# A change to a kernel

A Trainium2 kernel in raw Bass. Each change is traced through the code before it is run; then its result is given, and at the end why.

## The inputs

From the reference program:

~~~python
D_MODEL = 1024
BATCH = 1
SEQ = 512
DEPTH = 2
N_EVEN = (DEPTH + 1) // 2
N_ODD = DEPTH // 2
EPS = 1e-6
ROPE_THETA = 10000.0
NEG_INF = -1e30
TINY = 1e-30
FORCE_SCORE = 1e9
Q_BLOCK = 128
S5_WIDTH = D_MODEL // 2
S5_GROUP = 16
S5_GROUPS = S5_WIDTH // S5_GROUP
S5_STATE = 64
DT_MIN = 1e-3
DT_MAX = 1e-1
MLA_HEADS = 4
MLA_NOPE = 128
MLA_ROPE = 64
MLA_V = 128
MLA_WIDTH = MLA_HEADS * MLA_V
MLA_KV_RANK = D_MODEL // 4
MLA_Q_RANK = 3 * MLA_KV_RANK
EVEN_SPLITS = (S5_WIDTH, S5_WIDTH, MLA_Q_RANK, MLA_KV_RANK, MLA_ROPE, MLA_WIDTH)
EVEN_IN = sum(EVEN_SPLITS)
EVEN_MIX = S5_WIDTH + MLA_WIDTH
NSA_HEADS = 8
NSA_GROUPS = 2
NSA_REP = NSA_HEADS // NSA_GROUPS
NSA_DIM = 128
NSA_WIDTH = NSA_HEADS * NSA_DIM
NSA_KV = NSA_GROUPS * NSA_DIM
CMP_LEN = 32
CMP_STRIDE = 16
CMP_HIDDEN = 256
SEL_BLOCK = 64
SEL_TOP = 16
SEL_Q_CHUNK = 32
WINDOW = 512
ODD_SPLITS = (NSA_WIDTH, NSA_KV, NSA_KV, NSA_KV, NSA_KV, NSA_KV, NSA_KV, 3 * NSA_HEADS, NSA_WIDTH)
~~~

The reference program's inputs, by name, type and shape:

~~~text
x: float32 [1, 512, 1024]
c: float32 [1, 1024]
positions: int32 [1, 512]
pre_norm_g: float32 [2, 1024]
post_norm_g: float32 [2, 1024]
w_ada: float32 [2, 1024, 3072]
b_ada: float32 [2, 3072]
ev_w_in: float32 [1, 1024, 2624]
ev_lam_re: float32 [1, 32, 64]
ev_lam_im: float32 [1, 32, 64]
ev_log_dt: float32 [1, 32]
ev_b_re: float32 [1, 32, 64, 16]
ev_b_im: float32 [1, 32, 64, 16]
ev_c_re: float32 [1, 32, 16, 64]
ev_c_im: float32 [1, 32, 16, 64]
ev_d_skip: float32 [1, 32, 16]
ev_w_glu: float32 [1, 512, 512]
ev_b_glu: float32 [1, 512]
ev_q_norm_g: float32 [1, 768]
ev_kv_norm_g: float32 [1, 256]
ev_w_uq: float32 [1, 768, 768]
ev_w_ukv: float32 [1, 256, 1024]
ev_w_out: float32 [1, 1024, 1024]
od_w_in: float32 [1, 1024, 3608]
od_cmp_k_pe: float32 [1, 32, 128]
od_cmp_k_w1: float32 [1, 4096, 256]
od_cmp_k_w2: float32 [1, 256, 128]
od_cmp_v_pe: float32 [1, 32, 128]
od_cmp_v_w1: float32 [1, 4096, 256]
od_cmp_v_w2: float32 [1, 256, 128]
od_w_out: float32 [1, 1024, 1024]
~~~

## The kernel

This version passes the check below. Parts that the changes do not touch are left out, as marked.

~~~python
import concourse.bass as bass
from concourse import mybir
from contextlib import ExitStack
import math
import numpy as np
F32 = mybir.dt.float32
F32R = mybir.dt.float32r
I32 = mybir.dt.int32
ALU = mybir.AluOpType
ACT = mybir.ActivationFunctionType
AX = mybir.AxisListType
P = 128
S = 512
NT = S // P
D = 1024
KD = D // P
EPS = 1e-6
TINY = 1e-30
NEG = -1e30
W5 = 512
NG, NH, NP_ = 32, 16, 64
L = 8
NC = S // L
TAPS = L + 1
MH, NOPE, RO, MV = 4, 128, 64, 128
QR, KVR = 768, 256
EV_CQ, EV_KPE, EV_ZB = 2 * W5, 2 * W5 + QR + KVR, 2 * W5 + QR + KVR + RO
MSCALE = (NOPE + RO) ** -0.5
HN, GN, REP, DN = 8, 2, 4, 128
NW = HN * DN
OD_KC, OD_VC, OD_KS, OD_VS, OD_KW, OD_VW = (NW + i * GN * DN for i in range(6))
OD_GATE = NW + 6 * GN * DN
OD_Z = OD_GATE + 3 * HN
NSCALE = DN ** -0.5
CL, CS, CH = 32, 16, 256
NCMP = (S - CL) // CS + 1
SLOT = 2048
RING = 4
R0 = 4
C_GELU = math.sqrt(2.0 / math.pi)
PI_SAFE = 3.1415925
MAGIC = 12582912.0
TWO_PI = 2 * math.pi
PI_A = 6.28125
PI_B = float(np.float32(TWO_PI - 6.28125))
PI_C = TWO_PI - PI_A - PI_B
V_C, V_PRE, V_BADA, V_POST, V_QN, V_KVN, V_BGLU, V_DSK, V_N = 0, 8, 24, 72, 88, 94, 96, 100, 104
SEMS = """c_loaded half_ready col_done out_half w_loaded0 w_loaded1 w_loaded2 w_loaded3 vec_loaded const_loaded pos_loaded x_loaded lam_loaded
s5_loaded small_w_loaded ident_ready masks_ready pool_chain dve_chain act_chain colT_done col_ready sc_ready
mod_done mod_ready ssq_done msq_done rstd_ready xn_ready xT_done hT_act tab_abs tab_sin tab_cos
lam_exp lam_red lam_sin pw_ready stT_done st_act CT_done C_act BB_done B_ready GT_done GT_act
Kc_done Kc_act T_zero T_stored W1_ready G_ready
pj_done pj_act th_act z_pool u_stored u_back V_done z_dve zero_ready
Xs_ready Y_done Y_act YT_done y_skip y_sq y_arg y_tanh y_gelu glu_done glu_act ya_ready
cq_msq cq_rstd cq_scaled cqT_done cqT_act q_done q_act kv_done kv_act rope_done
s_done s_max s_exp s_scaled pt_done pt_act pt_dve o_dve out_done out_sq out_msq out_rstd out_gpg gpg_done gpg_ready
out_res kc_ready hid_done hid_tanh hid_sq hid_arg hid_ready cmp_done cmp_act cmp_rope cs_done cs_sub cs_exp cs_scaled
cpt_done cpt_act gate_act gate_ready stored v_act rope1 hT_dve pv_done mrow_act mcol_done macc_done kz_ready hidT_done hidT_act gT_done pad_ready rot_ready r8_ready wo_used w1_used w_hi w_lo mix_hi mix_lo h_hi h_lo gate_w""".split()
def build_trunk(nc, t):
    with ExitStack() as ctx:
        def sb(name, shape, dt=F32):
            return ctx.enter_context(nc.sbuf_tensor(name, shape, dt))
        sem = {n: ctx.enter_context(nc.semaphore(n)) for n in SEMS}
        bank = [ctx.enter_context(nc.psum_tensor(f"bank{i}", [P, 512], F32)) for i in range(8)]
        ident = sb("ident", [P, P])
        swap = sb("swap", [P, P])
        identb = sb("identb", [P, P], mybir.dt.bfloat16)
        cmaskb = sb("cmaskb", [P, P], mybir.dt.bfloat16)
        cmpmask = sb("cmpmask", [P, NT, NCMP])
        valid = sb("valid", [P, NT])
# ... lines 71 to 88 left out
        def sb_split(name, shape):
            full = sb(name, shape)
            return full, nc.alloc_sbuf_tensor_at(name + "_r", shape, F32R, offset=nc.sbuf_base - 4 * int(np.prod(shape[1:])))
# ... lines 92 to 107 left out
        ARENA = oMA + 512
        arena = sb("arena", [P, ARENA])
        arena0 = nc.sbuf_base - 4 * ARENA
        def at_r(name, off, *shape):
            return nc.alloc_sbuf_tensor_at(name, [P, *shape], F32R, offset=arena0 + 4 * off)
        def at(off, *shape):
            n = int(np.prod(shape))
            assert off + n <= ARENA, (off + n, ARENA)
            v = arena[:, off:off + n]
            if len(shape) == 2:
                v = v.rearrange("p (a b) -> p a b", a=shape[0])
            if len(shape) == 3:
                v = v.rearrange("p (a b c) -> p a b c", a=shape[0], b=shape[1])
            return v
        W1 = at(oW1, NG, TAPS * NH)
        GT = at(oGT, NG, P)
# ... lines 124 to 126 left out
        TP = at(oT, NG, P)
        NPW = 2 * TAPS + 2 * L + 2 * L + 3
# ... lines 129 to 131 left out
        BA, BB = at(oH + 1696, NG, NH), at(oH + 2208, NG, NH)
        Bb, iBb = at(oH + 2720, NG, NH), at(oH + 3232, NG, NH)
        C1, C2 = at(oH + 3744, NG, NH), at(oH + 4256, NG, NH)
        CN = Gc[0].rearrange("p a b -> p (a b)")[:, 0:512].rearrange("p (a b) -> p a b", a=4)
        U = at(oH, NG, NC)
# ... lines 137 to 164 left out
        vs, vw = at(8192, NT, GN * DN), at(9216, NT, GN * DN)
        R = [at(10240, CL, GN, NCMP), at(10240 + 1984, CL, GN, NCMP)]
# ... lines 167 to 169 left out
        NB = GN * NCMP
        hidT = [at(19424, 2, NB), at(19548, 2, NB)]
        kcT, kct = at(19920, GN, NCMP), at(19982, 2, NB)
        hid, hsq = [at(20592 + 256 * b, 2, P) for b in range(2)], [at(21104 + 256 * b, 2, P) for b in range(2)]
        vc = at(20106, GN, DN)
        gates = at(20362, NT, 3 * HN)
        cstat = at(20458, 4, 16)
        gT = at(21616, S)
        Pm1, PT1 = at(20592, 3, S), at(22128, 2, S)
        rt1, th1 = at(23152, 2, S), at(24176, 2, S)
        mix1 = at(25200, KD, S)
        xn1 = at(14336, NT, D)
        hlo1, hlo1r = mix1, at_r("hlo1_r", 25200, KD, S)
        mixr = [at_r("mix0_r", oGT, KD, S), hlo1r]
        w_high = [l0sr, at_r("w_high_r", 29296, SLOT)]
        sqj = at(oROT, 2, S)
        otmp1 = at(2048, 2, D)
        def cols(w, r0, nk, c0, c1):
            return w[r0:r0 + nk * P, c0:c1].rearrange("(k p) n -> p k n", p=P)
        ev_in, od_in = t["ev_w_in"][0], t["od_w_in"][0]
        loads = []
        def use(key, pieces, shape):
            loads.append((key, pieces, shape))
        def ada(l, j0, j1):
            for j in range(j0, j1):
                use(("ada", l, j), [(slice(0, 256), cols(t["w_ada"][l], 0, KD, 256 * j, 256 * j + 256))], (KD, 256))
        def colchunks(key, w, c0, n, r0=0, nk=KD, j0=0):
            for j in range(n // 256):
                use((key, j0 + j), [(slice(0, 256), cols(w, r0, nk, c0 + 256 * j, c0 + 256 * j + 256))], (nk, 256))
# ... lines 199 to 227 left out
            for j in range(4):
                use(("w1", b, j), [(slice(0, CH), cols(w1, 1024 * j, 8, 0, CH))], (8, CH))
        colchunks("z", od_in, OD_Z, 1024)
        colchunks("wout1", t["od_w_out"][0], 0, 1024)
        order = {key: n for n, (key, _, _) in enumerate(loads)}
        npieces = [len(p) for _, p, _ in loads]
        def loaded_count(n):
            return 16 * sum(npieces[m] for m in range(n % RING, n + 1, RING))
        def slot(key):
            n = order[key]
            nk, w = loads[n][2]
            return ring[:, n % RING, 0:nk * w].rearrange("p (k n) -> p k n", k=nk)
        SPLIT = [key for key, _, _ in loads if key[0] in ("wout0", "kc", "vc", "ks", "vs", "kw", "vw", "q", "z", "wout1")]
        sorder = {key: n for n, key in enumerate(SPLIT)}
        def hi(key):
            nk, w = loads[order[key]][2]
            return w_high[sorder[key] % 2][:, 0:nk * w].rearrange("p (k n) -> p k n", k=nk)
        def lo(key):
            nk, w = loads[order[key]][2]
            return ringr[:, order[key] % RING, 0:nk * w].rearrange("p (k n) -> p k n", k=nk)
        def split_high(act, a, key):
            n = sorder[key]
            w_ready(act, key)
            if n >= 2:
                name, count = last_use(SPLIT[n - 2])
                act.wait_ge(sem[name], count)
            a.copy(hi(key), slot(key)).then_inc(sem["w_hi"], 1)
        def split_low(dve, v, key):
            dve.wait_ge(sem["w_hi"], sorder[key] + 1)
            v.tensor_tensor(lo(key), slot(key), hi(key).bitcast(F32), ALU.subtract).then_inc(sem["w_lo"], 1)
        def next_split(n):
            if n == 0 or PJ1[n] == ("gate",) or PJ1[n][-1] % 2:
                return None
            key = weights1(PJ1[n])
            if PJ1[n - 1] != ("gate",) and weights1(PJ1[n - 1]) == key or key in (("q", 3), ("z", 0)):
                return None
            return SPLIT[sorder[key] + 1]
        def w_ready(eng, key):
            eng.wait_ge(sem[f"w_loaded{order[key] % RING}"], loaded_count(order[key]))
        scr_u = nc.dram_tensor("scr_u", (NG, NH, L, NC), F32, kind="Internal").ap()
        SB, TB, OB = [3, 4, 5], [6, 7], [1, 2]
        ssx, msx, rsx = st1[:, 0:4], st1[:, 4:8], st1[:, 8:12]
        ssq_c, msq_c, rst_c = st1[:, 12:28], st1[:, 28:36], st1[:, 36:44]
        sso, mso, rso = st1[:, 44:52], st1[:, 52:56], st1[:, 56:60]
        dtc = st1[0:32, 60:61]
        xin = t["x"][0].rearrange("(i p) d -> p i d", p=P)
        out = t["out"][0].rearrange("(i p) d -> i p d", p=P)
# ... lines 275 to 281 left out
        PJ1 = ([("cmp", kv, g) for kv in range(2) for g in range(GN)]
               + [x for br in range(2) for x in [("k", br, g) for g in range(GN)] + [("v", br, i) for i in range(NT)]]
               + [("q", f) for f in range(HN)] + [("gate",)] + [("z", f) for f in range(HN)])
        NJ0 = len(PJ0)
        QT = [("uqn", 0), ("uqn", 1), ("uqp", 0), ("uqn", 2), ("uqn", 3), ("uqp", 1)]
        def weights1(tile):
            kind = tile[0]
            if kind == "cmp":
                return (("kc", "vc")[tile[1]], 0)
            if kind == "k":
                return (("ks", "kw")[tile[1]], 0)
            if kind == "v":
                return (("vs", "vw")[tile[1]], 0)
            return (kind, tile[1] // 2)
# ... lines 296 to 317 left out
        def _(sp):
# ... lines 319 to 322 left out
            for n, (key, pieces, (nk, w)) in enumerate(loads):
# ... lines 324 to 326 left out
                for where, src in pieces:
                    sp.dma_start(slot(key)[:, :, where], src).then_inc(sem[f"w_loaded{n % RING}"], 16)
                if n == RING - 1:
                    sp.dma_start(xr[:], xin).then_inc(sem["x_loaded"], 16)
# ... lines 331 to 333 left out
            for i in range(NT):
                sp.wait_ge(sem["out_res"], 2 * (NT + i + 1))
                sp.dma_start(out[i], xr[:, i, :]).then_inc(sem["stored"], 16)
            sp.wait_ge(sem["stored"], 16 * NT)
        @block.gpsimd
        def _(pool):
            g = nc.gpsimd
            chain = [0]
            def link(ins):
                chain[0] += 1
                ins.then_inc(sem["pool_chain"], 1)
                pool.wait_ge(sem["pool_chain"], chain[0])
# ... lines 346 to 367 left out
            def rstd(l):
                for i in range(NT):
                    pool.wait_ge(sem["msq_done"], NT * l + i + 1)
                    g.tensor_tensor(rsx[:, i:i + 1], msx[:, i:i + 1], neghalf[:, 0:1], ALU.pow).then_inc(sem["rstd_ready"], 1)
            def residual(l):
                for i in range(NT):
                    pool.wait_ge(sem["out_msq"], NT * l + i + 1)
                    g.tensor_tensor(rso[:, i:i + 1], mso[:, i:i + 1], neghalf[:, 0:1], ALU.pow).then_inc(sem["out_rstd"], 1)
                    pool.wait_ge(sem["out_gpg"], 2 * (NT * l + i) + 1)
                    if l == 0 and i == 0:
                        pool.wait_ge(sem["x_loaded"], 32)
                    g.tensor_tensor(xr[:, i, 0:512], xr[:, i, 0:512], (otmp, otmp1)[l][:, i % 2, 0:512], ALU.add).then_inc(sem["out_res"], 1)
# ... lines 380 to 388 left out
            def silu2(z, tanh, n, first, f0=0):
                for f in range(f0, f0 + n):
                    pool.wait_ge(sem["th_act"], first + f - f0 + 1)
                    link(g.tensor_scalar(tanh[:, f % 2, :], tanh[:, f % 2, :], 1.0, None, ALU.add))
                    g.tensor_tensor(z[:, f, :], z[:, f, :], tanh[:, f % 2, :], ALU.mult).then_inc(sem["z_pool"], 1)
# ... lines 394 to 398 left out
            g.memset(vc, 0.0).then_inc(sem["pad_ready"], 1)
            pool.wait_ge(sem["hid_done"], 2)
            g.memset(PcT.rearrange("p h n -> p (h n)"), 0.0).then_inc(sem["pad_ready"], 1)
# ... lines 402 to 404 left out
        def _(act):
            a = nc.scalar
            chain = [0]
            def link(ins):
                chain[0] += 1
                ins.then_inc(sem["act_chain"], 1)
                act.wait_ge(sem["act_chain"], chain[0])
            X = lambda n: small[0:32, NPW + n, :]
# ... lines 413 to 445 left out
            def squares(l):
                for i in range(NT):
                    if l == 0 and i == 0:
                        act.wait_ge(sem["x_loaded"], 16)
                    if l == 1:
                        act.wait_ge(sem["out_res"], 2 * (i + 1))
                        act.wait_ge(sem["out_sq"], 2 * NT)
                        if i:
                            act.wait_ge(sem["ssq_done"], NT + i)
                    a.activation((hT[:, 2 * i:2 * i + 2, :] if l == 0 else sqj).rearrange("p k n -> p (k n)"), xr[:, i, :], ACT.Square, accum_out=ssx[:, i:i + 1]).then_inc(sem["ssq_done"], 1)
            def sines(n, sin_out, cos_out, sgn, r_ap, abs_ap):
                act.wait_ge(sem["tab_abs"], n + 1)
                a.activation(sin_out, r_ap, ACT.Sin, scale=sgn).then_inc(sem["tab_sin"], 1)
                a.activation(cos_out, abs_ap, ACT.Sin, scale=-1.0, bias=halfpi[:]).then_inc(sem["tab_cos"], 1)
            squares(0)
            def mod_rows(d0, d1):
                for d in range(d0, d1):
                    act.wait_ge(sem["mod_done"], 2 * d + 2)
                    if d >= 2:
                        act.wait_ge(sem["mcol_done"], d - 1)
                    a.copy(mrow[0:1, d % 2, :], bank[7 * (d % 2)][0:1, :]).then_inc(sem["mrow_act"], 1)
# ... lines 467 to 489 left out
            def hT_tiles(l):
                act.wait_ge(sem["mod_ready"], 3 + 3 * l)
                for k in range(0, KD, 2):
                    act.wait_ge(sem["xT_done"], KD * l + k + 1)
                    a.activation((hT, hlo1)[l][:, k, :], bank[k % 4][:, :], ACT.Identity, bias=mod[:, l, k:k + 1],
                                 scale=pre[:, l, k:k + 1]).then_inc(sem["hT_act"], 1)
                    if l == 1:
                        act.wait_ge(sem["hT_act"], 4 + k // 2 + 1)
                        a.copy(hTr[:, k, :], hlo1[:, k, :]).then_inc(sem["h_hi"], 1)
                        act.wait_ge(sem["hT_dve"], 4 + k // 2 + 1)
                        a.copy(hTr[:, k + 1, :], hlo1[:, k + 1, :]).then_inc(sem["h_hi"], 1)
            hT_tiles(0)
            def pj_wait(n):
                act.wait_ge(sem["pj_done"], n + 1)
            def z_tile(n, b, z, tanh, f, zn):
                pj_wait(n)
                if zn >= 2:
                    act.wait_ge(sem["z_pool"], zn - 1)
                link(a.copy(z[:, f, :], b[:, :]))
                a.activation(tanh[:, zn % 2, :], b[:, :], ACT.Tanh, scale=0.5).then_inc(sem["th_act"], 1)
            thj = th[:, 0, 0:256]
            def G_transposed(b0):
                for b in range(b0, b0 + 4):
                    act.wait_ge(sem["GT_done"], b + 1)
                    a.copy(GT[:, 4 * b:4 * b + 4, :].rearrange("p g n -> p (g n)"), bank[4 + b % 4][:, :]).then_inc(sem["GT_act"], 1)
# ... lines 515 to 528 left out
            for n, tile in enumerate(PJ0):
# ... lines 530 to 551 left out
                elif tile[0] == "kpe":
                    pj_wait(n)
                    a.copy(kpT, bank[n % 4][:, :]).then_inc(sem["pj_act"], 1)
                    act.wait_ge(sem["u_stored"], 64)
                    act.wait_ge(sem["r8_ready"], 1)
                    for s in range(L):
                        act.dma_start(U[NH * s:NH * s + NH, :, :], scr_u[:, :, s, :].rearrange("g h c -> h g c")).then_inc(sem["u_back"], 16)
# ... lines 559 to 577 left out
            for n in range(6):
                if n % 3 < 2:
                    act.wait_ge(sem["q_done"], n + 1)
                    a.copy(qnT[:, 2 * (n // 3) + n % 3, :], bank[n % 4][:, :]).then_inc(sem["q_act"], 1)
            for n in range(8):
                act.wait_ge(sem["kv_done"], n + 1)
                dst = knT[:, n, :] if n < 4 else vM[:, n - 4, :]
                a.copy(dst, bank[4 + n % 4][:, :]).then_inc(sem["kv_act"], 1)
            for f in range(4):
                act.wait_ge(sem["glu_done"], f + 1)
                a.activation(y2[:, f, :], bank[f][:, :], ACT.Tanh, scale=0.25, bias=hbg[:, f:f + 1]).then_inc(sem["glu_act"], 1)
            def mix_high(l, f, mix):
                if l == 0 and f < 4:
                    act.wait_ge(sem["ya_ready"], f + 1)
                else:
                    act.wait_ge(sem["o_dve"], f - 3 if l == 0 else MH + f + 1)
                a.copy(hTr[:, f, :], mix[:, f, :]).then_inc(sem["mix_hi"], 1)
            def attend(l, units, n0, Pb, PTb, nP, mix):
                N, per = len(units), len(units) // (MH, HN)[l]
                for n in range(N + 6):
# ... lines 598 to 610 left out
                    if 0 <= m < N and m % 2 == 0:
                        w = P * (units[m][1] + 1)
                        act.wait_ge(sem["pt_done"], n0 + m + 1)
                        if m >= 2:
                            act.wait_ge(sem["pv_done"], n0 + m - 1)
                        a.copy(PTb[:, m % 2, 0:w], bank[TB[m % 2]][:, 0:w]).then_inc(sem["pt_act"], 1)
            act.wait_ge(sem["rope_done"], 3)
            split_high(act, a, SPLIT[0])
# ... lines 619 to 621 left out
            def y_squares(l):
                for e in range(2):
                    for i in range(NT):
                        if e == 0:
                            act.wait_ge(sem["out_half"], l + 1)
                        else:
                            act.wait_ge(sem["out_done"], NT * l + i + 1)
                        n = NT * e + i
                        if n:
                            act.wait_ge(sem["out_sq"], 2 * NT * l + n)
                        a.activation(sqj[:, 0, :], bank[2 * i + e][:, :], ACT.Square, accum_out=sso[:, n:n + 1]).then_inc(sem["out_sq"], 1)
            y_squares(0)
            squares(1)
            for j in range(2):
                act.wait_ge(sem["gpg_done"], 3 + j)
                a.copy(gpg[:, 512 * j:512 * j + 512], bank[6 + j][:, :]).then_inc(sem["gpg_ready"], 1)
            act.wait_ge(sem["xn_ready"], 2 * NT)
            act.dma_start(th1[:, 0, :].bitcast(I32), t["positions"].to_broadcast([P, S])).then_inc(sem["pos_loaded"], 16)
            split_high(act, a, SPLIT[5])
            a.copy(wgate_hi[:], wgate[:]).then_inc(sem["gate_w"], 1)
            hT_tiles(1)
            sines(1, tabN[:, 1, :], tabN[:, 0, :], cst[:, 2:3], rt1[:, 0, :], rt1[:, 1, :])
            n0 = NJ0
            def hidden():
                for b in range(2):
                    src = bank[4 + b][0:NB, 0:CH].rearrange("p (e n) -> p e n", e=2)
                    if b == 1:
                        split_high(act, a, ("z", 0))
                        split_high(act, a, ("z", 1))
                    act.wait_ge(sem["hid_done"], b + 1)
                    a.copy(hid[b][0:NB], src).then_inc(sem["hid_sq"], 1)
                    a.activation(hsq[b][0:NB], src, ACT.Square).then_inc(sem["hid_sq"], 1)
                for b in range(2):
                    act.wait_ge(sem["hid_arg"], b + 1)
                    a.activation(hsq[b][0:NB], hsq[b][0:NB], ACT.Tanh, scale=C_GELU).then_inc(sem["hid_tanh"], 1)
            for n, tile in enumerate(PJ1):
                kind, b = tile[0], bank[n % 4]
                if next_split(n) and tile != ("z", 4):
                    split_high(act, a, next_split(n))
                if tile == ("z", 0):
                    hidden()
                if tile == ("z", 4):
                    for b2 in range(2):
                        act.wait_ge(sem["hidT_done"], b2 + 1)
                        a.copy(hidT[b2], bank[6 + b2][:, 0:P].rearrange("p (e n) -> p e n", e=2)[:, :, 0:NB]).then_inc(sem["hidT_act"], 1)
                    split_high(act, a, next_split(n))
                    act.wait_ge(sem["cmp_done"], 2)
                    act.wait_ge(sem["pad_ready"], 1)
                    a.mul(vc[0:NCMP].rearrange("p g n -> p (g n)"), bank[5][0:NCMP, 0:GN * DN], 0.5).then_inc(sem["cmp_act"], 1)
                if tile == ("z", 6):
                    for g in range(GN):
                        act.wait_ge(sem["cs_sub"], g + 1)
                        pc = Pc[g].rearrange("p a n -> p (a n)")
# ... lines 675 to 677 left out
                if kind == "v":
                    a.copy((vs, vw)[tile[1]][:, tile[2], :], b[:, 0:256]).then_inc(sem["v_act"], 1)
                elif kind == "gate":
                    a.activation(gT[0:3 * HN], b[0:3 * HN, :], ACT.Tanh, scale=0.5).then_inc(sem["gate_act"], 1)
                elif kind == "z":
                    z_tile(n0 + n, b, zT, th1, tile[1], 8 + tile[1])
            split_high(act, a, ("wout1", 1))
            act.wait_ge(sem["pad_ready"], 2)
            for h in range(HN):
                act.wait_ge(sem["cpt_done"], h + 1)
                a.copy(PcT[0:NCMP, h, :], bank[h % 2][0:NCMP, :]).then_inc(sem["cpt_act"], 1)
            attend(1, U1, N0, Pm1, PT1, 3, mix1)
            for j in range(2, 4):
# ... lines 691 to 693 left out
        def _(dve):
            v = nc.vector
            chain = [0]
            def link(ins):
                chain[0] += 1
                ins.then_inc(sem["dve_chain"], 1)
                dve.wait_ge(sem["dve_chain"], chain[0])
            X = lambda n: small[0:32, NPW + n, :]
# ... lines 702 to 708 left out
            def reduce_angle(k, r, ang, absr):
                link(v.tensor_scalar(k, ang, 1.0 / TWO_PI, MAGIC, ALU.mult, ALU.add))
                link(v.tensor_scalar(k, k, MAGIC, None, ALU.subtract))
                link(v.scalar_tensor_tensor(r, k, -PI_A, ang, ALU.mult, ALU.add))
                link(v.scalar_tensor_tensor(r, k, -PI_B, r, ALU.mult, ALU.add))
                link(v.scalar_tensor_tensor(r, k, -PI_C, r, ALU.mult, ALU.add))
                link(v.tensor_scalar(r, r, PI_SAFE, -PI_SAFE, ALU.min, ALU.max))
                return v.scalar_tensor_tensor(absr, r, -1.0, r, ALU.mult, ALU.max)
# ... lines 717 to 723 left out
            def mean_squares(l):
                for i in range(NT):
                    dve.wait_ge(sem["ssq_done"], NT * l + i + 1)
                    v.tensor_scalar(msx[:, i:i + 1], ssx[:, i:i + 1], 1.0 / D, EPS, ALU.mult, ALU.add).then_inc(sem["msq_done"], 1)
            def normalise(l, dst):
                for i in range(NT):
                    dve.wait_ge(sem["rstd_ready"], NT * l + i + 1)
                    v.tensor_scalar(dst[:, i, :], xr[:, i, :], rsx[:, i:i + 1], None, ALU.mult).then_inc(sem["xn_ready"], 1)
            tt = [at(oD + 2048 + 256 * q, 4, NP_) for q in range(4)]
            def cmul(o_re, o_im, a_re, a_im, b_re, b_im, n, last=False):
# ... lines 734 to 738 left out
                link(v.tensor_tensor(T3, a_im, b_re, ALU.mult))
                v.tensor_tensor(o_re, T0, T1, ALU.subtract).then_inc(sem["dve_chain"], 1)
                chain[0] += 1
                ins = v.tensor_tensor(o_im, T2, T3, ALU.add)
# ... lines 743 to 746 left out
            def sm(a0, n):
                return small[0:32, a0:a0 + n, :]
            def one(a0, n):
                return small[0:32, a0:a0 + 1, :].to_broadcast([32, n, NP_])
# ... lines 751 to 775 left out
            def square():
                cmul(sm(w_re, 1), sm(w_im, 1), sm(w_re, 1), sm(w_im, 1), sm(w_re, 1), sm(w_im, 1), 1)
# ... lines 778 to 797 left out
            def scales(l):
                v.scalar_tensor_tensor(pre[:, l, :], mod[:, l, KD:2 * KD], 1.0, col[:, V_PRE + KD * l:V_PRE + KD * l + KD], ALU.add, ALU.mult).then_inc(sem["mod_ready"], 1)
                v.tensor_tensor(gcol[:, l, :], mod[:, l, 2 * KD:], col[:, V_POST + KD * l:V_POST + KD * l + KD], ALU.mult).then_inc(sem["mod_ready"], 1)
            def modulation0():
                dve.wait_ge(sem["mcol_done"], 6)
                v.tensor_tensor(mod[:, 0, :], bank[1][:, 0:24], col[:, V_BADA:V_BADA + 24], ALU.add).then_inc(sem["mod_ready"], 1)
                dve.wait_ge(sem["mod_ready"], 1)
                scales(0)
# ... lines 806 to 818 left out
                    ins.then_inc(sem["macc_done"], 1)
            def modulation1():
                dve.wait_ge(sem["pj_act"], evac0[-1])
                v.tensor_tensor(mod[:, 1, :], m1raw[:], col[:, V_BADA + 24:V_BADA + 48], ALU.add).then_inc(sem["mod_ready"], 1)
                dve.wait_ge(sem["mod_ready"], 4)
                scales(1)
            modulation0()
            def hT_tiles(l):
                dve.wait_ge(sem["mod_ready"], 3 + 3 * l)
                for k in range(1, KD, 2):
                    dve.wait_ge(sem["xT_done"], KD * l + k + 1)
                    v.tensor_scalar((hT, hlo1)[l][:, k, :], bank[k % 4][:, :], pre[:, l, k:k + 1], mod[:, l, k:k + 1], ALU.mult, ALU.add).then_inc(sem["hT_dve"], 1)
                    if l == 1:
                        for k2 in (k - 1, k):
                            h_low(k2)
            def h_low(k):
                dve.wait_ge(sem["h_hi"], k + 1)
                v.tensor_tensor(hlo1r[:, k, :], hlo1[:, k, :], hTr[:, k, :].bitcast(F32), ALU.subtract).then_inc(sem["h_lo"], 1)
# ... lines 837 to 849 left out
            def powers(base, n, qq, rev):
                a_ = st[:, base:base + n, 8 * qq:8 * qq + 8]
                if rev:
                    a_ = a_[:, ::-1, :]
                return a_.rearrange("p t g -> p g t").unsqueeze(3).to_broadcast([P, 8, n, NH])
            def per_tap(m, n, qq):
                return m[:, 8 * qq:8 * qq + 8, :].unsqueeze(2).to_broadcast([P, 8, n, NH])
# ... lines 857 to 878 left out
                def co(base):
                    return st[:, base:base + L, gs].rearrange("p a g -> p g a").unsqueeze(3).to_broadcast([P, 16, L, L])
                def fi_(base):
                    return st[:, base:base + L, gs].rearrange("p b g -> p g b").unsqueeze(2).to_broadcast([P, 16, L, L])
# ... lines 883 to 891 left out
            v.tensor_scalar(rots[0:64], rots[0:64], -1.0, None, ALU.mult).then_inc(sem["rot_ready"], 1)
# ... lines 893 to 895 left out
            v.memset(r8b[:, :, 0:1], 0.0).then_inc(sem["r8_ready"], 1)
            dve.wait_ge(sem["r8_ready"], 1)
            dve.wait_ge(sem["rot_ready"], 1)
# ... lines 899 to 939 left out
            def rope(dst, x, cos, sin, q, tmp, scalar=1.0):
                A, B = tmp
                link(v.scalar_tensor_tensor(A, x, scalar, cos, ALU.mult, ALU.mult))
                for b0 in range(0, P, 2 * q):
                    lo, hi = slice(b0, b0 + q), slice(b0 + q, b0 + 2 * q)
                    link(v.scalar_tensor_tensor(B[lo], x[hi], scalar, sin[hi], ALU.mult, ALU.mult))
                    link(v.scalar_tensor_tensor(B[hi], x[lo], scalar, sin[lo], ALU.mult, ALU.mult))
                return v.tensor_tensor(dst, A, B, ALU.add)
# ... lines 948 to 951 left out
            v.tensor_copy(kz[64:128], kpT[64:128]).then_inc(sem["kz_ready"], 1)
            v.memset(kz[0:64], 0.0).then_inc(sem["kz_ready"], 1)
            dve.wait_ge(sem["kz_ready"], 1)
            v.memset(kpT[64:128], 0.0).then_inc(sem["kz_ready"], 1)
            for j in range(2):
                dve.wait_ge(sem["q_done"], 3 * j + 3)
# ... lines 958 to 966 left out
            def mix_low(l, f, mix):
                dve.wait_ge(sem["mix_hi"], 8 * l + f + 1)
                v.tensor_tensor(mixr[l][:, f, :], mix[:, f, :], hTr[:, f, :].bitcast(F32), ALU.subtract).then_inc(sem["mix_lo"], 1)
            def attend(l, units, n0, Pb, PTb, nP, heads, mix, z, gated):
                N, per = len(units), len(units) // heads
                f0 = (4, 0)[l]
                for n in range(N + 6):
# ... lines 974 to 993 left out
                    if 0 <= m < N and m % 2 == 1:
                        w = P * (units[m][1] + 1)
                        dve.wait_ge(sem["pt_done"], n0 + m + 1)
                        if m >= 2:
                            dve.wait_ge(sem["pv_done"], n0 + m - 1)
                        v.tensor_copy(PTb[:, m % 2, 0:w], bank[TB[m % 2]][:, 0:w]).then_inc(sem["pt_dve"], 1)
                    m = n - 4
                    if 0 <= m < N and (m + 1) % per == 0:
                        h = m // per
                        dve.wait_ge(sem["pv_done"], n0 + m + 1)
                        v.scalar_tensor_tensor(mix[:, f0 + h, :], bank[OB[h % 2]][:, :], 0.5, z[:, h, :], ALU.mult, ALU.mult).then_inc(sem["o_dve"], 1)
            dve.wait_ge(sem["z_pool"], 8)
# ... lines 1006 to 1029 left out
            hT_tiles(1)
            dve.wait_ge(sem["gate_w"], 1)
            v.tensor_tensor(wgater[:], wgate[:], wgate_hi[:].bitcast(F32), ALU.subtract).then_inc(sem["gate_w"], 1)
            dve.wait_ge(sem["pos_loaded"], 32)
            ang = th1[:, 0, :]
            link(v.tensor_copy(rt1[:, 1, :], ang.bitcast(I32)))
            link(v.tensor_scalar(ang, rt1[:, 1, :], cst[:, 0:1], None, ALU.mult))
            reduce_angle(rt1[:, 1, :], rt1[:, 0, :], ang, rt1[:, 1, :]).then_inc(sem["tab_abs"], 1)
            dve.wait_ge(sem["tab_cos"], 2)
            link(v.tensor_scalar(tabN[:, 2:4, :].rearrange("p a n -> p (a n)"), tabN[:, 0:2, :].rearrange("p a n -> p (a n)"), NSCALE, None, ALU.mult))
            n0 = len(PJ0)
            rt = (rt1[:, 0, :], rt1[:, 1, :])
            for n, tile in enumerate(PJ1):
                kind, b = tile[0], bank[n % 4]
                if kind != "z" and next_split(n):
                    split_low(dve, v, next_split(n))
                if kind in ("cmp", "k", "q"):
                    dve.wait_ge(sem["pj_done"], n0 + n + 1)
                if kind == "cmp":
                    kv, gg = tile[1:]
                    for e in range(2):
                        ins = v.tensor_tensor(R[kv][:, CS * e:CS * e + CS, gg, :],
                                              b[:, CS * e:CS * e + CS * NCMP].rearrange("p (n l) -> p l n", l=CS),
                                              peT[:, CL * kv + CS * e:CL * kv + CS * e + CS].unsqueeze(2).to_broadcast([P, CS, NCMP]), ALU.add)
                        ins.then_inc(sem["kc_ready"], 1)
                elif kind == "k":
                    rope((ksT, kwT)[tile[1]][:, tile[2], :], b[:, :], tabN[:, 2, :], tabN[:, 3, :], 64, rt).then_inc(sem["rope1"], 1)
                    dve.wait_ge(sem["rope1"], sum(x[0] in ("k", "q") for x in PJ1[:n + 1]))
                elif kind == "q":
                    rope(qT[:, tile[1], :], b[:, :], tabN[:, 0, :], tabN[:, 1, :], 64, rt).then_inc(sem["rope1"], 1)
                    dve.wait_ge(sem["rope1"], sum(x[0] in ("k", "q") for x in PJ1[:n + 1]))
            dve.wait_ge(sem["gT_done"], 1)
            v.tensor_scalar(gates.rearrange("p i n -> p (i n)"), bank[6][:, 0:NT * 3 * HN], 0.5, 0.5, ALU.mult, ALU.add).then_inc(sem["gate_ready"], 1)
            split_low(dve, v, ("z", 0))
            for b in range(2):
                dve.wait_ge(sem["hid_sq"], 2 * (b + 1))
                hv, qv = hid[b][0:NB], hsq[b][0:NB]
                link(v.tensor_scalar(qv, qv, 0.044715, 1.0, ALU.mult, ALU.add))
                v.tensor_tensor(qv, qv, hv, ALU.mult).then_inc(sem["hid_arg"], 1)
            for b in range(2):
                hv, qv = hid[b][0:NB], hsq[b][0:NB]
                dve.wait_ge(sem["hid_tanh"], b + 1)
                v.scalar_tensor_tensor(hv, qv, 1.0, hv, ALU.add, ALU.mult).then_inc(sem["hid_ready"], 1)
            split_low(dve, v, ("z", 1))
            split_low(dve, v, ("z", 2))
            dve.wait_ge(sem["cmp_done"], 1)
# ... lines 1076 to 1079 left out
            split_low(dve, v, ("wout1", 0))
            dve.wait_ge(sem["gate_ready"], 1)
            for b in range(GN):
                pc4 = Pc[b].rearrange("p (r i) n -> p r i n", r=REP)
# ... lines 1084 to 1106 left out
        def _(pe):
# ... lines 1108 to 1111 left out
            def mod_row(d):
                if d >= 2:
                    pe.wait_ge(sem["mrow_act"], d - 1)
                for j in (2 * d, 2 * d + 1):
                    key = ("ada", 0, j)
                    w_ready(pe, key)
                    for k in range(KD):
                        ins = m.matmul(bank[7 * (d % 2)][0:1, 256 * (j % 2):256 * (j % 2) + 256], sc[:, k:k + 1], slot(key)[:, k, :],
                                       start=k == 0, stop=k == KD - 1)
                    ins.then_inc(sem["mod_done"], 1)
            def mod_cols(d):
                pe.wait_ge(sem["mrow_act"], d + 1)
                for f in range(4):
                    ins = m.transpose(bank[1][:, 4 * d + f:4 * d + f + 1], mrow[0:1, d % 2, P * f:P * f + P], ident[0:1, 0:1])
                ins.then_inc(sem["mcol_done"], 1)
            pe.wait_ge(sem["sc_ready"], 2)
            mod_row(0)
# ... lines 1129 to 1153 left out
            def gate_rows(l):
                pe.wait_ge(sem["mod_ready"], 3 + 3 * l)
                if l == 0:
                    pe.wait_ge(sem["C_act"], 3)
                else:
                    pe.wait_ge(sem["out_gpg"], 2 * NT)
                for k in range(KD):
                    ins = m.matmul(bank[6 + k // 4][:, P * (k % 4):P * (k % 4) + P], gcol[:, l, k:k + 1].to_broadcast([P, P]), ident[:], start=True, stop=True)
                    if k % 4 == 3:
                        ins.then_inc(sem["gpg_done"], 1)
# ... lines 1164 to 1175 left out
                        pe.wait_ge(sem["hT_dve"], 4 * l + (k - 5) // 2 + 1)
# ... lines 1177 to 1181 left out
            def h_ready(l):
                pe.wait_ge(sem["hT_act"], 4 * (l + 1))
                pe.wait_ge(sem["hT_dve"], 4 * (l + 1))
# ... lines 1185 to 1187 left out
            def f_tile(b, w, c0, rhs=hT, nk=KD):
                for k in range(nk):
                    ins = m.matmul(b[:, :], w[:, k, c0:c0 + P], rhs[:, k, :], start=k == 0, stop=k == nk - 1)
                return ins
            def t_tile(b, w, i, n):
                for k in range(KD):
                    ins = m.matmul(b, hT[:, k, P * i:P * i + P], w[:, k, 0:n], start=k == 0, stop=k == KD - 1)
                return ins
            def s5_transposes(b0):
                for b in range(b0, b0 + 4):
                    if b % 2 == 0:
                        pe.wait_ge(sem["G_ready"], b // 2 + 1)
                    if b == 0:
                        pe.wait_ge(sem["st_act"], 8)
                        pe.wait_ge(sem["gpg_ready"], 2)
                    if b >= 4:
                        pe.wait_ge(sem["GT_act"], b - 3)
                    for g in range(4):
                        ins = m.transpose(bank[4 + b % 4][:, P * g:P * g + P], Gc[(b // 2) % 2][:, 4 * (b % 2) + g, :], ident[:])
                    ins.then_inc(sem["GT_done"], 1)
            def s5_kernels(b0):
                for b in range(b0, b0 + 4):
                    pe.wait_ge(sem["W1_ready"], b // 2 + 1)
                    pe.wait_ge(sem["GT_act"], min(8, b + 5))
                    if b >= 4:
                        pe.wait_ge(sem["Kc_act"], b - 3)
                    for g in range(4):
                        ins = m.matmul(bank[4 + b % 4][0:NH, P * g:P * g + P], Bb[:, 4 * b + g, :], W1[:, 4 * b + g, 0:L * NH], start=True, stop=True)
                    ins.then_inc(sem["Kc_done"], 1)
            def s5_states():
                pe.wait_ge(sem["u_back"], 16 * L)
                pe.wait_ge(sem["GT_act"], 8)
                pe.wait_ge(sem["Kc_act"], 8)
                for b in range(4):
                    for g in range(8):
                        ins = m.matmul(bank[4 + b][:, NC * g:NC * g + NC], GT[:, 8 * b + g, :], U[:, 8 * b + g, :], start=True, stop=True)
                    ins.then_inc(sem["V_done"], 1)
# ... lines 1225 to 1237 left out
            def s5_features():
                pe.wait_ge(sem["Y_act"], 8)
                for f in range(4):
                    for s in range(L):
                        ins = m.transpose(bank[4 + f][:, NC * s:NC * s + NC], Yc[:, s, P * f:P * f + P], ident[0:NC, 0:NC])
                    ins.then_inc(sem["YT_done"], 1)
            def pj_free(n):
                if n >= 4:
                    kinds = [x[0] for x in PJ0[:n - 3]]
                    nz = sum(x in ("za", "zb") for x in kinds)
                    last = PJ0[n - 4][0]
                    if last in ("za", "zb"):
                        pe.wait_ge(sem["th_act"], nz)
                    else:
                        pe.wait_ge(sem["pj_act"], evac0[n - 4])
# ... lines 1253 to 1264 left out
                    pe.wait_ge(sem["macc_done"], 2 * tile[1] + 2)
# ... lines 1266 to 1316 left out
            def attend(units, n0, scores, Pb, PTb, heads, h0, values, extra):
                N, per = len(units), len(units) // heads
                def evacuated(m_):
                    pe.wait_ge(sem[("pt_act", "pt_dve")[m_ % 2]], n0 // 2 + m_ // 2 + 1)
                for n in range(N + 3):
# ... lines 1322 to 1338 left out
                    if u >= 0:
# ... lines 1340 to 1349 left out
                        for j in range(i + 1):
                            ins = m.matmul(dst, values(h, b, j), PTb[:, u % 2, P * j:P * j + P], start=first and j == 0, stop=last_b and j == i)
                        ins.then_inc(sem["pv_done"], 1)
            def scores0(dst, h, i, b, w):
                m.matmul(dst[:, 0:w], qnT[:, h, P * i:P * i + P], knT[:, h, 0:w], start=True, stop=False)
                m.matmul(dst[:, 0:w], qpT[:, h // 2, P * i:P * i + P], (kpT, kz)[h % 2][:, 0:w], start=False, stop=False)
# ... lines 1356 to 1358 left out
            pe.wait_ge(sem["rope_done"], 3)
            pe.wait_ge(sem["kz_ready"], 3)
            pe.wait_ge(sem["glu_act"], 4)
            attend(U0, 0, scores0, Pm, PT, MH, 0, lambda h, b, j: vM[:, j, P * h:P * h + P], None)
            def three(dst, ah, al, bh, bl, start, stop):
                m.matmul(dst, ah, bh, start=start, stop=False)
                m.matmul(dst, ah, bl, start=False, stop=False)
                return m.matmul(dst, al, bh, start=False, stop=stop)
            def output(l):
                for j in range(4):
                    key = (f"wout{l}", j)
                    pe.wait_ge(sem["w_lo"], sorder[key] + 1)
                    for ks in ([range(KD - 1), range(KD - 1, KD)] if j == 0 else [range(KD)]):
                        if j == 0:
                            pe.wait_ge(sem["mix_lo"], 8 * l + ks[-1] + 1)
                        if j == 0 and ks[0] == 0:
                            pe.wait_ge(sem["o_dve"], (MH, MH + HN)[l])
# ... lines 1376 to 1384 left out
                    if j in (0, 2):
                        ins.then_inc(sem["wo_used"], 1)
            output(0)
            gate_rows(1)
            x_transposes(1, xn1)
            def pj1_free(n):
                if n < 4:
                    pe.wait_ge(sem[("hT_act", "hT_dve")[n % 2]], 4 + n // 2 + 3)
                    return
                done = PJ1[:n - 3]
                kind = PJ1[n - 4][0]
                count = sum(x[0] == kind for x in done)
                if kind == "cmp":
                    pe.wait_ge(sem["kc_ready"], 2 * count)
                elif kind in ("k", "q"):
                    pe.wait_ge(sem["rope1"], sum(x[0] in ("k", "q") for x in done))
                elif kind == "v":
                    pe.wait_ge(sem["v_act"], count)
                elif kind == "gate":
                    pe.wait_ge(sem["gate_act"], 1)
                else:
                    pe.wait_ge(sem["th_act"], 8 + count)
            def hidden():
                pe.wait_ge(sem["kc_ready"], 8)
                for b in range(2):
                    for j in range(4):
                        key = ("w1", b, j)
                        w_ready(pe, key)
                        for l in range(8):
                            ins = m.matmul(bank[4 + b][0:NB, 0:CH], R[b][:, 8 * j + l, :, :].rearrange("p g n -> p (g n)"),
                                           slot(key)[:, l, :], start=j + l == 0, stop=j == 3 and l == 7)
                        if j < 3:
                            ins.then_inc(sem["w1_used"], 1)
                    ins.then_inc(sem["hid_done"], 1)
            def compressed():
                pe.wait_ge(sem["small_w_loaded"], 80)
                for b in range(2):
                    pe.wait_ge(sem["hid_ready"], b + 1)
                    for e in range(2):
                        ins = m.transpose(bank[6 + b][:, 64 * e:64 * e + NB], hid[b][0:NB, e, :], ident[0:NB, 0:NB])
                    ins.then_inc(sem["hidT_done"], 1)
                pe.wait_ge(sem["hidT_act"], 2)
                for e in range(2):
                    ins = m.matmul(bank[4][:, 0:NB], w2[:, 0, e, :], hidT[0][:, e, :], start=e == 0, stop=e == 1)
# ... lines 1429 to 1434 left out
            def compressed_scores():
                pe.wait_ge(sem["cmp_rope"], 1)
                pe.wait_ge(sem["rope1"], 12)
                for g in range(GN):
                    for r in range(REP):
                        for i in range(NT):
                            c0 = NCMP * (NT * r + i)
                            ins = m.matmul(bank[6 + g][:, c0:c0 + NCMP], qT[:, REP * g + r, P * i:P * i + P], kcT[:, g, :], start=True, stop=True)
                    ins.then_inc(sem["cs_done"], 1)
            for n, tile in enumerate(PJ1):
                if tile == ("z", 0):
                    hidden()
                    pe.wait_ge(sem["gate_act"], 1)
                    for i in range(NT):
                        ins = m.transpose(bank[6][:, 24 * i:24 * i + 24], gT[0:24, P * i:P * i + P], ident[0:24, 0:24])
                    ins.then_inc(sem["gT_done"], 1)
                if tile == ("z", 4):
                    pe.wait_ge(sem["gate_ready"], 1)
                    compressed()
                if tile == ("z", 6):
# ... lines 1455 to 1457 left out
                if kind == "gate":
                    pe.wait_ge(sem["gate_w"], 2)
                else:
                    key = weights1(tile)
                    pe.wait_ge(sem["w_lo"], sorder[key] + 1)
                for k in range(KD):
                    if n == 0:
                        pe.wait_ge(sem["h_lo"], k + 1)
                    first, last = k == 0, k == KD - 1
                    if kind == "gate":
# ... lines 1468 to 1476 left out
            for h in range(HN):
                if h % REP == 0:
                    pe.wait_ge(sem["cs_scaled"], h // REP + 1)
                if h >= 2:
                    pe.wait_ge(sem["cpt_act"], h - 1)
                for i in range(NT):
                    ins = m.transpose(bank[h % 2][0:NCMP, P * i:P * i + P], Pc[h // REP][:, NT * (h % REP) + i, :], ident[:])
                ins.then_inc(sem["cpt_done"], 1)
            def scores1(dst, h, i, b, w):
                m.matmul(dst[:, 0:w], qT[:, h, P * i:P * i + P], (ksT, kwT)[b][:, h // REP, 0:w], start=True, stop=False)
            def extra(dst, h, i):
                m.matmul(dst, vc[:, h // REP, :], PcT[:, h, P * i:P * i + P], start=True, stop=False)
            pe.wait_ge(sem["v_act"], 8)
            pe.wait_ge(sem["cmp_act"], 1)
            pe.wait_ge(sem["cpt_act"], HN)
            attend(U1, N0, scores1, Pm1, PT1, HN, MH, lambda h, b, j: (vs, vw)[b][:, j, DN * (h // REP):DN * (h // REP) + DN], extra)
            output(1)
_INS = ['x', 'c', 'positions', 'pre_norm_g', 'post_norm_g', 'w_ada', 'b_ada', 'ev_w_in', 'ev_lam_re', 'ev_lam_im', 'ev_log_dt',
# ... lines 1495 to 1497 left out
def _constants():
    f = np.float32
    half_n, half_m = DN // 2, RO // 2
    inv = lambda half: (f(10000.0) ** (-np.arange(half, dtype=f) / f(half))).astype(f)
    p = np.arange(P)
    return np.stack([inv(half_n)[p % half_n], inv(half_m)[p % half_m], np.where(p < half_n, f(1), f(-1)),
                     np.where(p % RO < half_m, f(1), f(-1))], axis=1).astype(f)
def kernel(**inputs):
# ... lines 1506 to 1511 left out
    for name in _INS:
        a = _np.ascontiguousarray(inputs[name])
        arrays[f"in_{name}"] = a
        t[name] = nc.dram_tensor(f"in_{name}", a.shape, _mybir.dt.from_np(a.dtype), kind="ExternalInput").ap()
    arrays["in_cst"] = _constants()
    t["cst"] = nc.dram_tensor("in_cst", (P, 4), F32, kind="ExternalInput").ap()
    t["out"] = nc.dram_tensor("out_0", (1, S, D), F32, kind="ExternalOutput").ap()
# ... lines 1519 to 1522 left out
~~~

## The check

Each version is built for the chip and then run in the instruction-level simulator with its race detector on. The run must end, and the outputs must be finite and agree with the reference within bounds. A version can fail by a data race, a semaphore race, a deadlock, NaN or inf, wrong values, a read of memory that it has not written, or a refusal by the build. The simulator fills memory that was never written with NaN and refuses most reads of bytes that still belong to an earlier tile.

## Change 1, to the kernel above

~~~diff
--- before.py
+++ after.py
@@ -55,7 +55,7 @@
 cq_msq cq_rstd cq_scaled cqT_done cqT_act q_done q_act kv_done kv_act rope_done
 s_done s_max s_exp s_scaled pt_done pt_act pt_dve o_dve out_done out_sq out_msq out_rstd out_gpg gpg_done gpg_ready
 out_res kc_ready hid_done hid_tanh hid_sq hid_arg hid_ready cmp_done cmp_act cmp_rope cs_done cs_sub cs_exp cs_scaled
-cpt_done cpt_act gate_act gate_ready stored v_act rope1 hT_dve pv_done mrow_act mcol_done macc_done kz_ready hidT_done hidT_act gT_done pad_ready rot_ready r8_ready wo_used w1_used w_hi w_lo mix_hi mix_lo h_hi h_lo gate_w""".split()
+cpt_done cpt_act gate_act gate_ready stored v_act rope1 hT_dve pv_done mrow_act mcol_done macc_done kz_ready hidT_done hidT_act gT_done pad_ready rot_ready r8_ready wo_used w1_used w_hi w_lo R_hi R_lo mix_hi mix_lo h_hi h_lo gate_w""".split()
 def build_trunk(nc, t):
     with ExitStack() as ctx:
         def sb(name, shape, dt=F32):
@@ -182,6 +182,8 @@
         hlo1, hlo1r = mix1, at_r("hlo1_r", 25200, KD, S)
         mixr = [at_r("mix0_r", oGT, KD, S), hlo1r]
         w_high = [l0sr, at_r("w_high_r", 29296, SLOT)]
+        Rr = at_r("R_r", 10240, 2, CL * NB)
+        R_high = at_r("R_high", 14336, 2, CL * NB)
         sqj = at(oROT, 2, S)
         otmp1 = at(2048, 2, D)
         def cols(w, r0, nk, c0, c1):
@@ -237,7 +239,7 @@
             n = order[key]
             nk, w = loads[n][2]
             return ring[:, n % RING, 0:nk * w].rearrange("p (k n) -> p k n", k=nk)
-        SPLIT = [key for key, _, _ in loads if key[0] in ("wout0", "kc", "vc", "ks", "vs", "kw", "vw", "q", "z", "wout1")]
+        SPLIT = [key for key, _, _ in loads if key[0] in ("wout0", "kc", "vc", "ks", "vs", "kw", "vw", "q", "w1", "z", "wout1")]
         sorder = {key: n for n, key in enumerate(SPLIT)}
         def hi(key):
             nk, w = loads[order[key]][2]
@@ -259,7 +261,7 @@
             if n == 0 or PJ1[n] == ("gate",) or PJ1[n][-1] % 2:
                 return None
             key = weights1(PJ1[n])
-            if PJ1[n - 1] != ("gate",) and weights1(PJ1[n - 1]) == key or key in (("q", 3), ("z", 0)):
+            if PJ1[n - 1] != ("gate",) and weights1(PJ1[n - 1]) == key:
                 return None
             return SPLIT[sorder[key] + 1]
         def w_ready(eng, key):
@@ -645,9 +647,8 @@
             def hidden():
                 for b in range(2):
                     src = bank[4 + b][0:NB, 0:CH].rearrange("p (e n) -> p e n", e=2)
-                    if b == 1:
-                        split_high(act, a, ("z", 0))
-                        split_high(act, a, ("z", 1))
+                    for key in [("w1", b, j) for j in range(1, 4)] + [("w1", 1, 0) if b == 0 else ("z", 0)]:
+                        split_high(act, a, key)
                     act.wait_ge(sem["hid_done"], b + 1)
                     a.copy(hid[b][0:NB], src).then_inc(sem["hid_sq"], 1)
                     a.activation(hsq[b][0:NB], src, ACT.Square).then_inc(sem["hid_sq"], 1)
@@ -656,10 +657,14 @@
                     a.activation(hsq[b][0:NB], hsq[b][0:NB], ACT.Tanh, scale=C_GELU).then_inc(sem["hid_tanh"], 1)
             for n, tile in enumerate(PJ1):
                 kind, b = tile[0], bank[n % 4]
+                if tile == ("z", 0):
+                    hidden()
                 if next_split(n) and tile != ("z", 4):
                     split_high(act, a, next_split(n))
-                if tile == ("z", 0):
-                    hidden()
+                if tile == ("q", 0):
+                    for b2 in range(2):
+                        act.wait_ge(sem["kc_ready"], 4 * b2 + 4)
+                        a.copy(R_high[:, b2, :], R[b2].rearrange("p l g n -> p (l g n)")).then_inc(sem["R_hi"], 1)
                 if tile == ("z", 4):
                     for b2 in range(2):
                         act.wait_ge(sem["hidT_done"], b2 + 1)
@@ -1043,6 +1048,10 @@
                 kind, b = tile[0], bank[n % 4]
                 if kind != "z" and next_split(n):
                     split_low(dve, v, next_split(n))
+                if tile[0] == "q" and tile[1] in (1, 2):
+                    b2 = tile[1] - 1
+                    dve.wait_ge(sem["R_hi"], b2 + 1)
+                    v.tensor_tensor(Rr[:, b2, :], R[b2].rearrange("p l g n -> p (l g n)"), R_high[:, b2, :].bitcast(F32), ALU.subtract).then_inc(sem["R_lo"], 1)
                 if kind in ("cmp", "k", "q"):
                     dve.wait_ge(sem["pj_done"], n0 + n + 1)
                 if kind == "cmp":
@@ -1060,7 +1069,8 @@
                     dve.wait_ge(sem["rope1"], sum(x[0] in ("k", "q") for x in PJ1[:n + 1]))
             dve.wait_ge(sem["gT_done"], 1)
             v.tensor_scalar(gates.rearrange("p i n -> p (i n)"), bank[6][:, 0:NT * 3 * HN], 0.5, 0.5, ALU.mult, ALU.add).then_inc(sem["gate_ready"], 1)
-            split_low(dve, v, ("z", 0))
+            for key in SPLIT[sorder[("w1", 0, 1)]:sorder[("z", 0)] + 1]:
+                split_low(dve, v, key)
             for b in range(2):
                 dve.wait_ge(sem["hid_sq"], 2 * (b + 1))
                 hv, qv = hid[b][0:NB], hsq[b][0:NB]
@@ -1405,14 +1415,15 @@
                 else:
                     pe.wait_ge(sem["th_act"], 8 + count)
             def hidden():
-                pe.wait_ge(sem["kc_ready"], 8)
                 for b in range(2):
+                    pe.wait_ge(sem["R_lo"], b + 1)
                     for j in range(4):
                         key = ("w1", b, j)
-                        w_ready(pe, key)
+                        pe.wait_ge(sem["w_lo"], sorder[key] + 1)
                         for l in range(8):
-                            ins = m.matmul(bank[4 + b][0:NB, 0:CH], R[b][:, 8 * j + l, :, :].rearrange("p g n -> p (g n)"),
-                                           slot(key)[:, l, :], start=j + l == 0, stop=j == 3 and l == 7)
+                            ls = slice(NB * (8 * j + l), NB * (8 * j + l) + NB)
+                            ins = three(bank[4 + b][0:NB, 0:CH], R_high[:, b, ls], Rr[:, b, ls],
+                                        hi(key)[:, l, :], lo(key)[:, l, :], j + l == 0, j == 3 and l == 7)
                         if j < 3:
                             ins.then_inc(sem["w1_used"], 1)
                     ins.then_inc(sem["hid_done"], 1)
~~~

### Trace

1. The hunks in order.
 - SEMS: new `R_hi`, `R_lo`.
 - Views: `Rr` F32R at 10240, 2 x 1984 words. `R_high` F32R at 14336, 2 x 1984 words.
 - `SPLIT`: gains the eight `w1` keys. `sorder` shifts for z and wout1.
 - `next_split`: no longer returns None for ("q",3) and ("z",0).
 - ScalarE `hidden()`: splits w1 pieces before each `hid_done` wait. The call moves ahead of the `next_split` branch.
 - ScalarE at ("q",0): copies R to `R_high`, increments `R_hi`.
 - VectorE at ("q",1) and ("q",2): subtracts into `Rr`, increments `R_lo`.
 - VectorE after the PJ1 loop: `split_low` from ("w1",0,1) through ("z",0) in place of ("z",0) alone.
 - TensorE `hidden()`: the `kc_ready` and `w_ready` waits go; `R_lo` and `w_lo` waits come; each matmul becomes `three`, into banks 4 and 5.

2. Views. NB = GN*NCMP = 2*31 = 62, and CL*NB = 1984. `R[0]` covers 10240 to 12224 and `R[1]` 12224 to 14208, so `Rr` lies exactly over R in the same order (l, g, n). The slice `NB * (8 * j + l)` therefore names the same 62 columns as `R[b][:, 8*j+l]`. `R_high` covers 14336 to 18304. The last slice starts at 62*31 = 1922 and ends at 1984. The shapes agree: 62 stationary columns, 256 moving columns, output [62, 256] fp32 in one bank (1 KiB).

3. Is `R_high` free when written? It lies on `xn1` (14336 to 18432). The ScalarE queue has passed `hT_tiles(1)`, whose last trip waits `hT_dve` for 8. VectorE produces that count only after `xT_done` reaches 16, so the transposes reading `xn1` are done. Lines 167 to 169, which may place other layer-1 tensors there, are left out; no guess is made.

4. Are the bytes of R written before they are read? At ("q",0) ScalarE waits `kc_ready` for 4 and then 8. Each cmp tile adds 2, and kv = 0 has two tiles, so 4 covers `R[0]` and 8 covers `R[1]`. VectorE waits `R_hi` for b2+1 before the in-place subtraction, so the ScalarE reads of R finished first. TensorE waits `R_lo`, which follows both. The removed `kc_ready` wait is implied by this chain.

5. Split numbering. With wout0 first, the printed order gives wout0 0..3, kc 4, vc 5, ks 6, vs 7, kw 8, vw 9, q 10..13. If w1 is loaded after q and before z, as lines 224 on show for z, w1 is 14..21, z 22..25, wout1 26..29. `next_split` at ("q",6) has key ("q",3), so it returns item 14, ("w1",0,0). ScalarE and VectorE both take it in their loops. At ("q",7) the odd index gives None, and ("gate",) gives None. At ("z",0) it gives ("z",1), but VectorE's test `kind != "z"` excludes it there.

6. So after the VectorE loop ends, `w_lo` has reached 15: items 0 to 14. Who performs item 15, ("w1",0,1)? Only the new loop `for key in SPLIT[sorder[("w1", 0, 1)]:sorder[("z", 0)] + 1]`. It stands after two lines the diff leaves in place: `dve.wait_ge(sem["gT_done"], 1)` and the write of `gates` from bank 6.

7. Who raises `gT_done`? On TensorE, in the PJ1 loop at ("z",0): `hidden()` comes first, then the `gate_act` wait, four transposes of `gT`, and `ins.then_inc(sem["gT_done"], 1)`. That is the only increment printed, and it is queued behind all of `hidden()`.

8. TensorE `hidden()` by hand.
 - b = 0, j = 0: `R_lo` >= 1 holds after ("q",1). `w_lo` >= 15 holds. Eight l trips of three matmuls run and `w1_used` becomes 1.
 - b = 0, j = 1: `pe.wait_ge(sem["w_lo"], sorder[key] + 1)` asks for 16. `w_lo` stands at 15.
 TensorE stops here, with the gate transposes behind it.

9. VectorE by hand. After ("q",7) it has nothing to do for gate and z tiles, leaves the loop, and waits `gT_done` >= 1, which is 0. Its item 15 subtraction is behind this wait. TensorE waits for VectorE's 16th `w_lo`, and VectorE waits for TensorE's `gT_done`. Can another engine supply either? `w_lo` is incremented only in `split_low` on VectorE, and nothing on ScalarE or GpSimd raises `gT_done` in the printed lines. The cycle is closed.

10. Would the exact numbering matter? If `sorder` differed by an offset, item ("w1",0,1) would still be the one after ("w1",0,0), and its `split_low` would still be behind `gT_done`. The earlier kernel escaped because TensorE's `hidden()` needed only `w_loaded` and `kc_ready` there; ("z",0), split after `gT_done`, was needed only after `hidden()`.

11. ScalarE in the same place. Its `hidden()` splits item 15 after the last use of ("q",3), and item 16 after the last use of ("w1",0,0). Item 17 needs the last use of ("w1",0,1), which TensorE never reaches, so ScalarE also halts. `last_use` is left out, but the w1 release counters `w1_used` and `hid_done` exist. The gate tile's Tanh came earlier, so `gate_act` is not the obstacle.

12. Remaining places. `lo(key)` overwrites the ring slot of a w1 piece only after `w_hi` shows the high copy has read it, and the reload is held by the same release counters. `three` sets `start` on the first matmul of bank 4 or 5 and `stop` on the last, so one group per bank stays well formed.

13. Weighing. The wait cycle between `w_lo` 16 and `gT_done` 1 is fixed by program order on two queues and holds on every schedule. The only other open point is what the unseen layout puts at 14336, which is a possibility without evidence. The forecast is that the version stops in a deadlock at the first w1 pieces of TensorE's `hidden()`.

Verdict before the run: it deadlocks (chance of passing: 3 in 100).

### Result

The version deadlocked.

~~~text
DeadlockException: Deadlock detected!
simulate(): machine quiescent with 65 timeline(s) still parked — deadlock:
  core 0 I-191: parked on SemWait { wait: SyncWait { sync_type: semaphore, id: 232, ant_name: Some("w1_used"), wait_mode: sem_ge_imm, wait_value: Some(2), wait_reg: None }, receive_overhead_ns: 0 }
  core 0 I-2495: parked on SemWait { wait: SyncWait { sync_type: semaphore, id: 227, ant_name: Some("gT_done"), wait_mode: sem_ge_imm, wait_value: Some(1), wait_reg: None }, receive_overhead_ns: 7 }
  core 0 I-334: parked on SemWait { wait: SyncWait { sync_type: semaphore, id: 154, ant_name: Some("th_act"), wait_mode: sem_ge_imm, wait_value: Some(9), wait_reg: None }, receive_overhead_ns: 35 }
[cut]
~~~

## Trying a fix

Steps 6 to 9 found this fault. I-2495 is VectorE parked on `gT_done` for 1, with the `split_low` of ("w1", 0, 1) queued behind it; I-191 wants `w1_used` at 2, which TensorE cannot raise without that piece. The message is cut before any `w_lo` line.

~~~diff
--- before.py
+++ after.py
@@ -1068,8 +1068,8 @@
                     rope(qT[:, tile[1], :], b[:, :], tabN[:, 0, :], tabN[:, 1, :], 64, rt).then_inc(sem["rope1"], 1)
                     dve.wait_ge(sem["rope1"], sum(x[0] in ("k", "q") for x in PJ1[:n + 1]))
+            for key in SPLIT[sorder[("w1", 0, 1)]:sorder[("z", 0)] + 1]:
+                split_low(dve, v, key)
             dve.wait_ge(sem["gT_done"], 1)
             v.tensor_scalar(gates.rearrange("p i n -> p (i n)"), bank[6][:, 0:NT * 3 * HN], 0.5, 0.5, ALU.mult, ALU.add).then_inc(sem["gate_ready"], 1)
-            for key in SPLIT[sorder[("w1", 0, 1)]:sorder[("z", 0)] + 1]:
-                split_low(dve, v, key)
             for b in range(2):
                 dve.wait_ge(sem["hid_sq"], 2 * (b + 1))
~~~

VectorE now supplies every `w_lo` that TensorE's `hidden()` needs before it waits for `gT_done`. ScalarE's highs need only `w1_used` and `hid_done`, and ("z", 0) can be split before the last w1 piece is used. `gate_ready` is first needed at ("z", 4), so bank 6 stays ordered. The remaining risk is what left-out lines place under `R_high` at 14336, and the release counts in `last_use`. Both look likely to hold, so a pass is expected. Chance of passing: 84 in 100.

The patched version passed the check.

The run confirms that the moved loop ends the wait cycle; it was not run on a chip. The patch cures the fault and gives up no part of the change, since `gT_done` comes only after `hidden()` anyway. The forecast's "need only `w1_used` and `hid_done`" is false: `split_high` also calls `w_ready`, and ("w1", 0, 1) follows the last use of ("q", 3). What it says of `last_use` and 14336 guesses at left-out lines.

## Why change 1 failed

On in-order queues, an instruction that another engine waits for must not stand behind a wait that only that engine's later instructions can satisfy. The rule comes from the code and the message. Before the change TensorE's `hidden()` needed only `kc_ready` and `w_ready`, and ("z", 0) was needed after it, so the old order was safe. A chip would hang too: the Trainium skill's page on debugging hangs lists unsatisfiable semaphore waits as a cause.

The trace in hindsight. The forecast of a deadlock was right. Steps 6 to 9 decided it, and they hold. In step 5 the line reference is off: line 224 is left out, and the printed w1 and z loads stand at lines 228 to 230. Its numbering before w1 rests on left-out loads, and step 10 shows that this does not matter. Step 11's release counts rest on `last_use`, and step 12's reload guard on left-out lines. Step 13's doubt about 14336 is untouched by the repair. The patched version keeps that placement and the simulator raised nothing there, which settles nothing about the chip.

To carry over. When a consumer such as TensorE's `hidden()` gains a wait on another engine's increments, check that no earlier wait on that engine's queue needs something the consumer's queue issues only afterwards.
